# A change to a kernel

A Trainium2 kernel in Tile for eight cores. Each change is traced through the code before it is run; then its result is given, and at the end why.

## The inputs

From the reference program:

~~~python
D_MODEL = 1024
BATCH = 1
SEQ = 2048
DEPTH = 1
GRID_W = 64
CTX_LEN = 256
N_MIXERS = 2
N_A_LAYERS = (DEPTH + N_MIXERS - 1) // N_MIXERS
N_B_LAYERS = DEPTH // N_MIXERS
EPS = 1e-6
HG_EXPAND = 128
HG_HEADS = D_MODEL // HG_EXPAND
HG_DK = HG_EXPAND
HG_DV = D_MODEL // HG_HEADS
HG_F = HG_HEADS * HG_DK
CHUNK = 64
D_RNN = D_MODEL
LRU_BLOCKS = 4
LRU_BW = D_RNN // LRU_BLOCKS
LRU_CONV_W = 4
LRU_C = 8.0
D_FF = 2816
FFN_CONV_W = 3
kernel_name = "hybrid_hgrn2_rglru_convffn_prefix_dit"
_drawn_inputs = setup_float32
def setup_float32(seed: int = 0) -> dict:
    key = jax.random.key(0)
    ks = iter(jax.random.split(key, 32))
    nrm = lambda shape, s: jax.random.normal(next(ks), shape, jnp.float32) * s
    D = D_MODEL
    a0 = jax.random.uniform(next(ks), (N_B_LAYERS, 2, D_RNN), jnp.float32, 0.9, 0.999)
    sig = a0 ** (1.0 / LRU_C)
    lam = jnp.log(sig) - jnp.log1p(-sig)
    return {
        "x": nrm((BATCH, SEQ, D), 1.0),
        "c": nrm((BATCH, D), 1.0),
        "ctx": nrm((BATCH, CTX_LEN, D), 1.0),
        "c_ctx": nrm((D,), 1.0),
        "w_ada": nrm((DEPTH, D, 6 * D), D ** -0.5),
        "b_ada": nrm((DEPTH, 6 * D), 0.02),
        "norm_g": 1.0 + nrm((DEPTH, 2, D), 0.02),
        "hg_w_in": nrm((N_A_LAYERS, D, 5 * D), D ** -0.5),
        "hg_lb_logits": nrm((N_A_LAYERS + 1, 2, HG_F), 0.1),
        "hg_gnorm": 1.0 + nrm((N_A_LAYERS, HG_DV), 0.02),
        "hg_w_out": nrm((N_A_LAYERS, D, D), D ** -0.5),
        "lru_w_in": nrm((N_B_LAYERS, D, 2 * D_RNN), D ** -0.5),
        "lru_conv_w": nrm((N_B_LAYERS, LRU_CONV_W, D_RNN), LRU_CONV_W ** -0.5),
        "lru_conv_b": nrm((N_B_LAYERS, D_RNN), 0.02),
        "lru_wa": nrm((N_B_LAYERS, 2, LRU_BLOCKS, LRU_BW, LRU_BW), LRU_BW ** -0.5),
        "lru_ba": nrm((N_B_LAYERS, 2, D_RNN), 0.02),
        "lru_wx": nrm((N_B_LAYERS, 2, LRU_BLOCKS, LRU_BW, LRU_BW), LRU_BW ** -0.5),
        "lru_bx": nrm((N_B_LAYERS, 2, D_RNN), 0.02),
        "lru_lambda": lam,
        "lru_w_out": nrm((N_B_LAYERS, D_RNN, D), D_RNN ** -0.5),
        "ffn_w_up": nrm((DEPTH, D, 2 * D_FF), D ** -0.5),
        "ffn_conv_w": nrm((DEPTH, FFN_CONV_W, 2 * D_FF), FFN_CONV_W ** -0.5),
        "ffn_conv_b": nrm((DEPTH, 2 * D_FF), 0.02),
        "ffn_w_down": nrm((DEPTH, D_FF, D), D_FF ** -0.5),
        "final_g": 1.0 + nrm((D,), 0.02),
    }
def setup_float32(seed=0):
    import zlib
    import numpy as np
    out = dict(_drawn_inputs(seed))
    spreads = {}
    factors = {'ctx': 8.0,
     'c_ctx': 6.804,
     'norm_g': 3.368,
     'hg_lb_logits': 8.0,
     'hg_gnorm': 4.748,
     'ffn_conv_b': 5.261,
     'final_g': 2.82}
    for name, (base, spread) in spreads.items():
        noise = np.random.default_rng([zlib.crc32(name.encode()), seed]).standard_normal(out[name].shape)
        drawn = base * np.exp(spread * noise) if base else spread * noise
        out[name] = __import__('jax').numpy.asarray(drawn.astype(out[name].dtype))
    for name, factor in factors.items():
        out[name] = (out[name] * factor).astype(out[name].dtype)
    return out
def setup_inputs():
    return {k: jnp.asarray(v).astype(jnp.bfloat16) for k, v in setup_float32(0).items()}
~~~

## The kernel

This version passes the check below. Parts that the changes do not touch are left out, as marked.

~~~python
import numpy as np
from contextlib import ExitStack
from concourse import mybir
import concourse.bass as bass
from concourse.libnrt import PhysicalAddress, get_dma_mask_from_physical
from concourse.replica_groups import logical_to_physical_core_id
from concourse.masks import make_identity
AF = mybir.ActivationFunctionType
ALU = mybir.AluOpType
F32 = mybir.dt.float32
BF = mybir.dt.bfloat16
U16 = mybir.dt.uint16
D = 1024
KT = 8
NB = 4
C = 64
FF = 2816
NF = 22
EPS = 1e-6
GROUPS = [list(range(8))]
O_WOUT = 0
O_Q0 = 16384
O_OSRC = 40960
O_XT = 49280
O_HB = 53440
O_HC = 78016
O_WIN = 90304
O_Q1 = 53440
O_Q2 = 78016
O_ST = 100544
O_Q3 = 100544
O_WDN = 121024
O_TMP = 159424
O_WADA = 188448
O_H2 = 166080
O_AV = 170240
O_LAT = 40960
O_CT = 189760
FG = [(0, 6), (6, 6), (12, 5), (17, 5)]
BO = (0, -1, 1, 2, 3)
LNEXP = "natural_log_exp_and_others"
def input_shard_spec():
    return {}
def kernel(tc, ins, outs):
    nc = tc.nc
    pe, act, dve, pool, sp = nc.tensor, nc.scalar, nc.vector, nc.gpsimd, nc.sync
    out = outs[0]
    es = ExitStack()
    with es:
        def spool(name, bufs=1, **kw):
            return es.enter_context(tc.sbuf_pool(name=name, bufs=bufs, **kw))
# ... lines 52 to 54 left out
        class Reg:
            def __init__(self, base):
                self.o = base
            def tile(self, shape, dt, name):
                n = 1
                for q in shape[1:]:
                    n *= q
                n *= 2 if dt in (BF, U16) else 4
                n = (n + 31) // 32 * 32
                t = mp.tile(shape, dt, name=name, offset=self.o, bufs=1, tag=name)
                self.o += n
                return t
        class Rot:
            def __init__(self, base, specs, bufs=2):
                self.m, self.nb = {}, {}
                for nm, nb, *bf in specs:
                    self.m[nm] = (base, nb)
                    self.nb[nm] = bf[0] if bf else bufs
                    base += nb * self.nb[nm]
                self.end = base
            def tile(self, shape, dt, name, tag=None):
                o, nb = self.m[tag or name]
                return mp.tile(shape, dt, name=name, offset=o, bufs=self.nb[tag or name],
                               tag="rot_" + (tag or name))
        ident = cst.tile([128, 128], BF, name="ident")
        make_identity(nc, ident[:])
        ones = cst.tile([128, 128], BF, name="ones")
        pool.memset(ones[:], 1.0)
        epst = cst.tile([128, 1], F32, name="epst")
        pool.memset(epst[:], EPS)
        half = cst.tile([128, 1], F32, name="half")
        pool.memset(half[:], -0.5)
        DDPOOL = True
# ... lines 88 to 92 left out
        xt = ep.tile([128, 2, D], BF, name="xt")
# ... lines 94 to 97 left out
        vc = cst.tile([16, 128], BF, name="vc")
        act.dma_start(out=vc[0:8, :], in_=ins["c"].rearrange("o (k p) -> (o k) p", p=128))
        act.dma_start(out=vc[8:16, :], in_=ins["c_ctx"].rearrange("(k p) -> k p", p=128))
        wada = epw.tile([128, KT, 256], BF, name="wada")
        wadb = epw.tile([128, KT, 512], BF, name="wadb")
        wada_v = ins["w_ada"][0].rearrange("(k p) n -> p k n", p=128)
        act.dma_start(out=wada[:], in_=wada_v[:, :, bass.ds(apid * 256, 256)])
        ct = ep.tile([32, D], BF, name="ct")
        sp.dma_start(out=ct[:], in_=ins["ctx"][0].rearrange("(r t) d -> r t d", r=8)[bass.ds(pid, 1), :, :]
                     .rearrange("o t d -> (o t) d"))
        win = wr.tile([128, KT, 5, 128], BF, name="win")
        win_v = ins["hg_w_in"][0].rearrange("(k p) (s h n) -> s p k h n", p=128, s=5, h=8)
        def load_win(s):
            return sp.dma_start(out=win[:, :, s, :],
                                in_=win_v[s][:, :, bass.ds(pid, 1), :].rearrange("p k o n -> p k (o n)"))
        load_win(1)
        load_win(2)
        v1 = cst.tile([80, 128], BF, name="v1")
        sp.dma_start(out=v1[0:16, :], in_=ins["norm_g"][0].rearrange("s (k p) -> (s k) p", p=128))
        sp.dma_start(out=v1[16:64, :], in_=ins["b_ada"].rearrange("o (k p) -> (o k) p", p=128))
        sp.dma_start(out=v1[68:69, :], in_=ins["hg_gnorm"][:, :])
        load_win(3)
        lbv = ins["hg_lb_logits"].rearrange("a e (h p) -> h (a e) p", p=128)
        sp.dma_start(out=v1[64:68, :], in_=lbv[bass.ds(pid, 1), :, :].rearrange("o a p -> (o a) p"))
        ps_es = ExitStack()
        pp = ps_es.enter_context(tc.psum_pool(name="pp", bufs=1))
        def after(dmas, inst):
            for d_ in dmas:
                tc.add_manual_dep(d_.ins, inst.ins.name,
                                  mybir.DependencyInfo(mybir.DependencyClass.Sync, mybir.DependencyReason.DATA),
                                  reason="order of the loads")
        act.preload_act_table_set(LNEXP)
        cps = pp.tile([128, 16], BF, name="cps", tag="tp", bufs=1)
        pe.transpose(cps[:], vc[:], ident[0:16, 0:16])
        cf = cst.tile([128, 16], F32, name="cf")
        dve.tensor_copy(out=cf[:], in_=cps[:])
        ce = cst.tile([128, 16], F32, name="ce")
# ... lines 135 to 137 left out
        csil = cst.tile([128, 16], BF, name="csil")
        dve.tensor_tensor(out=csil[:], in0=cf[:], in1=ce[:], op=ALU.mult)
        cs_v = csil[:].rearrange("p (s k) -> p k s", s=2)
        sq = ep.tile([128, D], BF, name="sq")
        sq2 = ep.tile([128, D], BF, name="sq2")
        ss = cst.tile([128, 3], F32, name="ss")
        rs = cst.tile([128, 3], F32, name="rs")
        xs = ep.tile([128, 2, D], BF, name="xs")
        cs = ep.tile([32, D], BF, name="cs")
        hs = ep.tile([128, NB, KT, C], BF, name="hs")
        hcs = ep.tile([128, KT, 32], BF, name="hcs")
        def norm_col(i, n):
            act.activation(out=rs[0:n, i:i + 1], in_=ss[0:n, i:i + 1], func=AF.Ln, scale=1.0 / D, bias=epst[0:n, :])
            act.activation(out=rs[0:n, i:i + 1], in_=rs[0:n, i:i + 1], func=AF.Exp, scale=-0.5)
        for i in range(2):
# ... lines 153 to 159 left out
            t = pp.tile([128, KT, 128], BF, name=f"xps{i}", tag="xp", bufs=1)
# ... lines 161 to 168 left out
        cxps = pp.tile([128, KT, 32], BF, name="cxps", tag="xp", bufs=1)
# ... lines 170 to 172 left out
        vps = pp.tile([128, 80], BF, name="vps", tag="tp", bufs=1)
        pe.transpose(vps[:, 0:69], v1[0:69, :], ident[0:69, 0:69])
        vec = cst.tile([128, 80], F32, name="vec")
        dve.tensor_copy(out=vec[:, 0:69], in_=vps[:, 0:69])
        gainv = vec[:, 68:69]
        msend = cst.tile([128, 6, 2], F32, name="msend")
        mrec1 = cst.tile([128, 8, 2, 2], F32, name="mrec1")
        mrec2 = cst.tile([128, 8, 4, 2], F32, name="mrec2")
        mps = pp.tile([128, 6, 2], F32, name="mps", tag="pj", bufs=4)
# ... lines 182 to 191 left out
        hb = [hp.tile([128, KT, 8, C], BF, name=f"hb{j}") for j in range(3)]
        hc = hp.tile([128, KT, 8, 32], BF, name="hc")
        hb.append(hp.tile([128, KT, 8, C], BF, name="hb3"))
# ... lines 195 to 202 left out
        shb = cst.tile([128, 2, KT], BF, name="shb")
        a1 = cst.tile([128, 2, KT], F32, name="a1")
# ... lines 205 to 209 left out
        after([load_win(s) for s in (0, 4)], a1i)
        after([sp.dma_start(out=wadb[:], in_=wada_v[:, :, bass.ds(pid * 512 + 2048, 512)])], a1i)
        xl = eq.tile([128, 2, D], BF, name="xl")
        sp.dma_start(out=xl[:], in_=ins["x"][0].rearrange("(r i p) d -> r p i d", r=8, p=128)[bass.ds(pid, 1)]
                     .rearrange("o p i d -> p (o i) d"))
        xh = eq.tile([2, D], BF, name="xh")
        sp.dma_start(out=xh[0:1, :], in_=ins["x"][0][bass.ds((pid * 256 + 2047) % 2048, 1), :])
        sp.dma_start(out=xh[1:2, :], in_=ins["x"][0][bass.ds((pid * 256 + 256) % 2048, 1), :])
# ... lines 218 to 221 left out
        hm = cst.tile([128, 2], F32, name="hm")
        after([sp.dma_start(out=hm[:], in_=hmd[bass.ds(pid, 1), :, :].rearrange("o p t -> p (o t)"))], a1i)
        cw = cst.tile([88, 2, 128], BF, name="cw")
        cwv = ins["ffn_conv_w"][0].rearrange("t (m p) -> t m p", p=128)
        after([sp.dma_start(out=cw[0:44, 0, :], in_=cwv[0])], a1i)
        after([sp.dma_start(out=cw[44:88, 0, :], in_=cwv[1])], a1i)
        after([sp.dma_start(out=cw[0:44, 1, :], in_=cwv[2])], a1i)
        after([sp.dma_start(out=cw[44:88, 1, :], in_=ins["ffn_conv_b"][0].rearrange("(m p) -> m p", p=128))], a1i)
        fgb = cst.tile([128, D], BF, name="fgb")
        after([sp.dma_start(out=fgb[:], in_=ins["final_g"][:].partition_broadcast(128))], a1i)
        wout = Reg(O_WOUT).tile([128, KT, D], BF, name="wout")
        wout_v = ins["hg_w_out"][0].rearrange("(k p) n -> p k n", p=128)
        wup_v = ins["ffn_w_up"][0].rearrange("(k p) (s n) -> p s k n", p=128, s=2)
        wupq = [Reg(o).tile([128, 2, KT, n * 128], BF, name=f"wup{i}") for i, (o, (f0, n)) in
                enumerate(zip((O_Q0, O_Q1, O_Q2, O_Q3), FG))]
        wdn = Reg(O_WDN).tile([128, NF, D], BF, name="wdn")
        wdn_v = ins["ffn_w_down"][0].rearrange("(k p) n -> p k n", p=128)
        def load_up(i):
            f0, n = FG[i]
            r = []
            for s_ in range(2):
                for k in range(0, KT, 4):
                    r.append(sp.dma_start(out=wupq[i][:, s_, k:k + 4, :], in_=wup_v[:, s_, k:k + 4, f0 * 128:(f0 + n) * 128]))
            return r
        lm = cst.tile([128, 8], F32, name="lm")
# ... lines 247 to 251 left out
        lb = cst.tile([128, 2], F32, name="lb")
        omlb = cst.tile([128, 2], F32, name="omlb")
        nomlb = cst.tile([128, 2], F32, name="nomlb")
# ... lines 255 to 259 left out
        scm = Reg(O_OSRC + 6144).tile([128, 512], BF, name="scm")
# ... lines 261 to 263 left out
        for d in range(2):
            mt = cst.tile([128, 4, 128], BF, name=f"msk{d}")
# ... lines 266 to 284 left out
        E0 = cst.tile([128, 2, 36], F32, name="E0")
        E1T = cst.tile([128, 2, 36], F32, name="E1T")
        GAM = cst.tile([128, 2, 36], F32, name="GAM")
        vt = [st.tile([128, 2, 128], BF, name="vc_t")] + [st.tile([128, 4, 128], BF, name=f"vt{j}") for j in range(NB)]
        E1 = [[None] * NB for _ in range(2)]
        sbf = st.tile([128, 2, 32, 128], BF, name="sbf")
        sT = [[st.tile([128, 4, 128], BF, name=f"sT{d}{i}") for i in range(2)] for d in range(2)]
        kel = [kelr.tile([128, 512], BF, name=f"kel{d}") for d in range(2)]
# ... lines 293 to 297 left out
        g1 = cst.tile([128, KT], F32, name="g1")
        sh2 = cst.tile([128, KT], F32, name="sh2")
        a2 = cst.tile([128, KT], F32, name="a2")
        g2 = cst.tile([128, KT], F32, name="g2")
        cwt = cst.tile([128, 4, 44], F32, name="cwt")
        xT = Reg(O_XT).tile([128, KT, 258], BF, name="xT")
        g2d = Reg(O_WADA + 4096).tile([128, KT, 128], BF, name="g2d")
        g2b = cst.tile([128, D], BF, name="g2b")
        LT = {}
        def qg_mm():
            bps2 = LT["b"] = pp.tile([128, 8], F32, name="bps2", tag="xp", bufs=1)
            for s, col in ((0, 0), (4, 4)):
                for k in range(KT):
                    pe.matmul(bps2[:, col:col + 1], lhsT=win[:, k, s, :], rhs=shb[:, 0, k:k + 1],
                              start=(k == 0), stop=(k == KT - 1))
        def qg_scale():
            for s, col in ((0, 0), (4, 4)):
                dve.tensor_copy(out=biv[:, col:col + 1], in_=LT["b"][:, col:col + 1])
                for k in range(KT):
                    dve.tensor_scalar(out=win[:, k, s, :], in0=win[:, k, s, :], scalar1=a1[:, 0, k:k + 1], scalar2=None,
                                      op0=ALU.mult)
        def mods_late():
            mps2 = LT["m"] = pp.tile([128, 6, 2], F32, name="mps2", tag="xp", bufs=1)
            for m in range(2, 6):
                for k in range(KT):
                    pe.matmul(mps2[:, m, :], lhsT=wadb[:, k, (m - 2) * 128:(m - 1) * 128], rhs=cs_v[:, k, :],
                              start=(k == 0), stop=(k == KT - 1))
        def mods_send():
            dve.tensor_copy(out=msend[:, 2:6, :], in_=LT["m"][:, 2:6, :])
            with tc.collective(replica_groups=GROUPS, shared_outs=[mrec2[:]], sems=1, stream="m") as cc:
                inc = cc.remote_dma_broadcast_einops(mrec2[:], msend[:, 2:6, :], remote_sem=cc.sems[0],
                                                     repeat="R P M F -> S P R M F")
                cc.wait_inc(cc.sems[0], inc, acquire=[mrec2[:]])
        def g2_vec():
            m2 = mrec2[:].rearrange("p r m s -> p (r m) s")
            dve.tensor_tensor(out=g1[:], in0=m2[:, 0:8, 0], in1=vec[:, 32:40], op=ALU.add)
            dve.tensor_tensor(out=sh2[:], in0=m2[:, 8:16, 0], in1=vec[:, 40:48], op=ALU.add)
            dve.tensor_tensor(out=a2[:], in0=m2[:, 16:24, 0], in1=vec[:, 48:56], op=ALU.add)
            dve.scalar_tensor_tensor(out=a2[:], in0=a2[:], scalar=1.0, in1=vec[:, 8:16], op0=ALU.add, op1=ALU.mult)
            dve.tensor_tensor(out=g2[:], in0=m2[:, 24:32, 0], in1=vec[:, 56:64], op=ALU.add)
            for k in range(KT):
                dve.tensor_scalar(out=g2d[:, k, :], in0=ident[:], scalar1=g2[:, k:k + 1], scalar2=None, op0=ALU.mult)
        def g2_mm(hh):
            t = LT["g", hh] = pp.tile([128, 512], F32, name="g2p", tag="xp", bufs=1)
            pe.matmul(t[:], lhsT=ones[:], rhs=g2d[:, 4 * hh:4 * hh + 4, :], start=True, stop=True)
        def g2_cp(hh):
            dve.tensor_copy(out=g2b[:, hh * 512:hh * 512 + 512], in_=LT["g", hh][:])
        def x_t(i):
            t = LT["x", i] = pp.tile([128, KT, 128], BF, name="xtp", tag="xp", bufs=1)
            for k in range(KT):
                pe.transpose(t[:, k, :], xl[:, i, k * 128:(k + 1) * 128], ident[:])
        def x_tc(i):
            dve.tensor_copy(out=xT[:, :, 1 + 128 * i:129 + 128 * i], in_=LT["x", i][:])
        def x_halo():
            t = LT["h"] = pp.tile([128, KT, 2], BF, name="xtp2", tag="tp", bufs=1)
            for k in range(KT):
                pe.transpose(t[:, k, :], xh[:, k * 128:(k + 1) * 128], ident[0:2, 0:2])
        def x_halo_c():
            dve.tensor_copy(out=xT[:, :, 0:258:257], in_=LT["h"][:])
        def conv_vec(i):
            t = LT["c", i] = pp.tile([128, 88], BF, name="cwp", tag="tp", bufs=1)
            pe.transpose(t[:], cw[:, i, :], ident[0:88, 0:88])
        def conv_vec_c(i):
            dve.tensor_copy(out=cwt[:, 2 * i:2 * i + 2, :].rearrange("p a m -> p (a m)"), in_=LT["c", i][:])
        ms = es.enter_context(ExitStack())
        ms.enter_context(tc.manual_schedule(engines={mybir.EngineType.Activation, mybir.EngineType.PE,
                                                     mybir.EngineType.DVE, mybir.EngineType.Pool}))
        bps = pp.tile([128, 8], F32, name="bps", tag="pj", bufs=4)
        biv = cst.tile([128, 8], F32, name="biv")
        def bias_col(s, which, col):
            for k in range(KT):
                pe.matmul(bps[:, col:col + 1], lhsT=win[:, k, s, :], rhs=shb[:, which, k:k + 1],
                          start=(k == 0), stop=(k == KT - 1))
        wc = Reg(O_OSRC).tile([128, KT, 3, 128], BF, name="wc")
# ... lines 372 to 376 left out
        for k in range(KT):
            act.mul(out=wc[:, k, 0:2, :], in_=win[:, k, 1:3, :], mul=a1[:, 1, k:k + 1])
            dve.tensor_scalar(out=win[:, k, 1:3, :], in0=win[:, k, 1:3, :], scalar1=a1[:, 0, k:k + 1], scalar2=None,
                              op0=ALU.mult)
        vbp = pp.tile([1, 2, 128], F32, name="vbp", tag="tp", bufs=1)
        vbr = cst.tile([1, 2, 128], BF, name="vbr")
# ... lines 383 to 386 left out
        for k in range(KT):
            pool.tensor_scalar(out=wc[:, k, 2, :], in0=win[:, k, 3, :], scalar1=a1[:, 1, k:k + 1], scalar2=0.0,
                               op0=ALU.mult, op1=ALU.add)
            dve.tensor_scalar(out=win[:, k, 3, :], in0=win[:, k, 3, :], scalar1=a1[:, 0, k:k + 1], scalar2=None,
                              op0=ALU.mult)
        after([sp.dma_start(out=wout[:, k:k + 4, :], in_=wout_v[:, k:k + 4, :]) for k in (0, 4)], a1i)
        after(load_up(0), a1i)
        pos = lambda b, d: (0 if d == 0 else 32) if b < 0 else (4 + 8 * b if d == 0 else 8 * b)
        ops = []
        GRP = ((0, -1), (1, 2), (3,))
        NPH = 2 * len(GRP) + 2
        grp_of = {b: i for i, g_ in enumerate(GRP) for b in g_}
        res = {"pj": 4, "tp": 1, "u": 1, "xp": 1, "sg": 6, "kk": 4, "bb": 3, "e2": 2, "kec": 2, "q_": 2, "S0": 5, "S1": 5,
               "ktf": 3}
        class Op:
            def __init__(self, eng, cost, fn, deps=(), acq=None, rel=(), ph=None, ready=0.0, bias=0.0):
                self.eng, self.cost, self.fn, self.deps = eng, cost, fn, [d_ for d_ in deps if d_ is not None]
                self.acq, self.rel, self.ph, self.ready, self.bias = acq, list(rel), ph, ready, bias
                self.readers = 0
                for o in self.rel:
                    o.readers += 1
                self.end = None
                ops.append(self)
        BOL = [(b, d) for b in BO for d in range(2)]
        ARR = {0: 26.0, -1: 27.6, 1: 30.6, 2: 33.6, 3: 36.5}
        T = {}
        M, SGO, KKO, LNO, SCO, DDO, E0O, E2O, EEO, KEO, TPO, KTO = ({} for _ in range(12))
        VO, VCO, UO, GMO = {}, {}, {}, {}
        SB_O = {}
        def w_of(b, d):
            return (lambda k: wc[:, k, d, :]) if b < 0 else (lambda k: win[:, k, 1 + d, :])
        def dims(b):
            n = 256 if b < 0 else 512
            return n, n // C
        def mm512(key, name, w, h, n=512):
            ps = pp.tile([128, 512], F32, name=name, tag="pj", bufs=4)
            for k in range(KT):
                pe.matmul(ps[:, 0:n], lhsT=w(k), rhs=h[:, k, :, :], start=(k == 0), stop=(k == KT - 1))
            T[key] = ps
        def f_m(b, d):
            mm512(("z", b, d), "zps", w_of(b, d), hc if b < 0 else hb[b], dims(b)[0])
        def f_s(b, d):
            n = dims(b)[0]
            sg = T["sg", b, d] = tmp.tile([128, 512], F32, name="sg")
            bc = (5 if b < 0 else 1) + d
            act.activation(out=sg[:, 0:n], in_=T["z", b, d][:, 0:n], func=AF.Sigmoid, bias=biv[:, bc:bc + 1])
        def f_kk(b, d):
            n = dims(b)[0]
            kk = T["kk", b, d] = kkr.tile([128, 512], BF, name="kk")
            pool.tensor_scalar(out=kk[:, 0:n], in0=T["sg", b, d][:, 0:n], scalar1=nomlb[:, d:d + 1],
                               scalar2=omlb[:, d:d + 1], op0=ALU.mult, op1=ALU.add)
        def f_ln(b, d):
            n = dims(b)[0]
            sg = T["sg", b, d]
            act.activation(out=sg[:, 0:n], in_=sg[:, 0:n], func=AF.Ln, scale=omlb[:, d:d + 1], bias=lb[:, d:d + 1])
        def f_scan(b, d):
            n = dims(b)[0]
            lf = T["sg", b, d]
            bb = T["bb", b, d] = tmp.tile([128, 512], F32, name="bb")
            r = slice(None, None, 1 if d == 0 else -1)
            dve.tensor_tensor_scan(out=bb[:, 0:n][:, r], data0=scm[:, 0:n], data1=lf[:, 0:n][:, r], initial=0.0,
                                   op0=ALU.mult, op1=ALU.add)
        def views(b, d):
            n, nch = dims(b)
            ref, last = (C // 2, C - 1) if d == 0 else (C - 1 - C // 2, 0)
            return (T["bb", b, d][:, 0:n].rearrange("p (c t) -> p c t", t=C),
                    T["sg", b, d][:, 0:n].rearrange("p (c t) -> p c t", t=C), ref, last, nch)
        def f_dd(b, d):
            b3, d3, ref, last, nch = views(b, d)
            pool.tensor_tensor(out=d3, in0=b3, in1=b3[:, :, ref:ref + 1].to_broadcast([128, nch, C]), op=ALU.subtract)
        def f_e0(b, d):
            b3, d3, ref, last, nch = views(b, d)
            act.activation(out=E0[:, d, pos(b, d):pos(b, d) + nch], in_=b3[:, :, ref], func=AF.Exp)
        def f_e2(b, d):
            b3, d3, ref, last, nch = views(b, d)
            n = dims(b)[0]
            e2 = T["e2", b, d] = tmp.tile([128, 512], BF, name="e2")
            act.activation(out=e2[:, 0:n], in_=T["sg", b, d][:, 0:n], func=AF.Exp, scale=-1.0)
            act.activation(out=E1T[:, d, pos(b, d):pos(b, d) + nch], in_=d3[:, :, last], func=AF.Exp)
        def f_ee(b, d):
            ee = E1[d][b] = st.tile([128, 512], BF, name=f"qe_{d}_{b}")
            act.activation(out=ee[:], in_=T["sg", b, d][:], func=AF.Exp)
        def f_ke(b, d):
            n = dims(b)[0]
            ke = st.tile([128, 512], BF, name=f"ke_{d}_{b}") if b >= 0 else tmp.tile([128, 256], BF, name="kec")
            dve.tensor_tensor(out=ke[:, 0:n], in0=T["kk", b, d][:, 0:n], in1=T["e2", b, d][:, 0:n], op=ALU.mult)
            T["ke", b, d] = ke
        def f_tp(b, d):
            tp = T["tp", b, d] = pp.tile([128, 4, 128], BF, name="tp", tag="tp", bufs=1)
            for i in range(dims(b)[0] // 128):
                pe.transpose(tp[:, i, :], T["ke", b, d][:, i * 128:(i + 1) * 128], ident[:])
        def f_kt(b, d, eng):
            n4 = dims(b)[0] // 128
            if d == 0:
                kt = mp.tile([128, 4, 128], BF, name=f"kt_{d}_{b}", tag="ktf", bufs=3, offset=ktf)
            else:
                kt = st.tile([128, n4, 128], BF, name=f"kt_{d}_{b}")
            (dve.tensor_copy if eng == "DVE" else act.copy)(out=kt[:, 0:n4, :], in_=T["tp", b, d][:, 0:n4, :])
            T["kt", b, d] = kt
        def f_v(b):
            h = hc if b < 0 else hb[b]
            ps = pp.tile([128, 4, 128], F32, name="vps2", tag="pj", bufs=4)
            g = 4 if b < 0 else 2
            for i in range(dims(b)[0] // 128):
                pe.matmul(ps[:, i, :], lhsT=ones[0:1, :], rhs=vbr[0:1, 1 if b < 0 else 0, :], start=True, stop=False)
                for k in range(KT):
                    w = wc[:, k, 2, :] if b < 0 else win[:, k, 3, :]
                    pe.matmul(ps[:, i, :], lhsT=h[:, k, i * g:(i + 1) * g, :].rearrange("p r t -> p (r t)"), rhs=w,
                              start=False, stop=(k == KT - 1))
            T["v", b] = ps
        def f_vc(b):
            n4 = dims(b)[0] // 128
            act.copy(out=vt[b + 1][:, 0:n4, :], in_=T["v", b][:, 0:n4, :])
        def f_u(b, d):
            ue = pp.tile([128, 4, 128], F32, name="ue", tag="ue")
            uo = pp.tile([128, 4, 128], F32, name="uo", tag="uo")
            kt, v_ = T["kt", b, d], vt[b + 1]
            for i in range(dims(b)[1] // 2):
                pe.matmul(ue[:, i, :], lhsT=kt[0:64, i, :], rhs=v_[0:64, i, :], start=True, stop=True)
                pe.matmul(uo[:, i, :], lhsT=kt[64:128, i, :], rhs=v_[64:128, i, :], start=True, stop=True)
            T["u", b, d] = (ue, uo)
        def f_gam(b, d):
            lo, hi = pos(b, d), pos(b, d) + dims(b)[1]
            step = -1 if d == 0 else 1
            if b < 0:
                lo, hi = (lo + 1, hi) if d == 0 else (lo, hi - 1)
            dve.tensor_tensor(out=GAM[:, d, lo:hi], in0=E0[:, d, lo:hi], in1=E1T[:, d, lo + step:hi + step], op=ALU.mult)
        def f_sbf(b, d, c, eng, prev):
            p = pos(b, d) + c
            step = -1 if d == 0 else 1
            o, i = sbf[:, d, b * 8 + c, :], T["S", prev][:]
            if eng == "Pool":
                pool.tensor_scalar(out=o, in0=i, scalar1=E1T[:, d, p + step:p + step + 1], scalar2=E0[:, d, p:p + 1],
                                   op0=ALU.mult, op1=ALU.mult)
            elif eng == "ACT":
                act.mul(out=o, in_=i, mul=GAM[:, d, p:p + 1])
            else:
                dve.tensor_scalar(out=o, in0=i, scalar1=GAM[:, d, p:p + 1], scalar2=None, op0=ALU.mult)
        def f_st(b, d, c, prev, key):
            u = T["u", b, d][c % 2][:, c // 2, :]
            s2 = T["S", key] = mp.tile([128, 128], F32, name="S", tag=f"S{d}", bufs=5, offset=O_ST + 2560 * d)
            if prev is None:
                dve.tensor_copy(out=s2[:], in_=u)
            else:
                p = pos(b, d) + c
                dve.scalar_tensor_tensor(out=s2[:], in0=T["S", prev][:], scalar=GAM[:, d, p:p + 1], in1=u,
                                         op0=ALU.mult, op1=ALU.add)
        def f_q(b):
            mm512(("q", b), "qps", lambda k: win[:, k, 0, :], hb[b])
        def f_qs(b):
            sg = T["qs", b] = tmp.tile([128, 512], BF, name="sgq", tag="sg")
            act.activation(out=sg[:], in_=T["q", b][:], func=AF.Sigmoid, bias=biv[:, 0:1])
        def f_qq(b):
            q_ = T["q_", b] = tmp.tile([128, 512], BF, name="q_")
            dve.scalar_tensor_tensor(out=q_[:], in0=T["q", b][:], scalar=biv[:, 0:1], in1=T["qs", b][:], op0=ALU.add,
                                     op1=ALU.mult)
        def f_qe(b, d):
            dve.tensor_tensor(out=E1[d][b][:], in0=E1[d][b][:], in1=T["q_", b][:], op=ALU.mult)
        def f_g(b):
            mm512(("g", b), "gps", lambda k: win[:, k, 4, :], hb[b])
        def f_gs(b):
            sg = T["gs", b] = tmp.tile([128, 512], BF, name="sgg", tag="sg")
            act.activation(out=sg[:], in_=T["g", b][:], func=AF.Sigmoid, bias=biv[:, 4:5])
        def f_gg(b):
            g_ = T["gg", b] = st.tile([128, 512], BF, name=f"g_{b}")
            dve.scalar_tensor_tensor(out=g_[:], in0=T["g", b][:], scalar=biv[:, 4:5], in1=T["gs", b][:], op0=ALU.add,
                                     op1=ALU.mult)
        c3 = lambda t_: t_[:].rearrange("p (c t) -> p c t", t=C)
        def f_kel(b, d):
            ea = 0 if d == 0 else 32
            pool.tensor_copy(out=c3(kel[d])[:, :, ea:ea + 32], in_=c3(T["ke", b, d])[:, :, ea:ea + 32])
        def f_sc(b, d):
            sc = T["sc", b, d] = pp.tile([128, 4, 128], F32, name="sc", tag="pj", bufs=4)
            ea, la = (0, 32) if d == 0 else (32, 0)
            ke = T["ke", b, d]
            for i in range(4):
                o3 = sc[:, i, :].rearrange("p (c t) -> p c t", t=C)
                q3 = c3(E1[d][b])[:, 2 * i:2 * i + 2, :]
                pe.matmul(o3[:, :, ea:ea + 32], lhsT=kel[d][:, i * 128:(i + 1) * 128], rhs=q3[:, :, ea:ea + 32],
                          start=True, stop=True)
                pe.matmul(o3[:, :, la:la + 32], lhsT=ke[:, i * 128:(i + 1) * 128], rhs=q3[:, :, la:la + 32],
                          start=True, stop=True)
        def f_mk(b, d, it):
            dve.copy_predicated(out=sT[d][it % 2][:], mask=msk[d][:].bitcast(U16), data=T["sc", b, d][:])
        def f_o(b, it):
            op = T["o", b] = pp.tile([128, 512], F32, name="op", tag="pj", bufs=4)
            for i in range(4):
                sl = op[:, i * 128:(i + 1) * 128]
                pe.matmul(sl, lhsT=vt[b + 1][:, i, :], rhs=sT[0][it % 2][:, i, :], start=True, stop=False)
                pe.matmul(sl, lhsT=vt[b + 1][:, i, :], rhs=sT[1][it % 2][:, i, :], start=False, stop=False)
                for c in (2 * i, 2 * i + 1):
                    for d in range(2):
                        pe.matmul(op[:, c * C:(c + 1) * C], lhsT=sbf[:, d, b * 8 + c, :],
                                  rhs=E1[d][b][:, c * C:(c + 1) * C], start=False, stop=(c % 2 == 1 and d == 1))
        def f_sq(b):
            sq_ = T["osq", b] = tmp.tile([128, 512], BF, name="osq", tag="q_")
            act.activation(out=sq_[:], in_=T["o", b][:], func=AF.Square)
        def f_ms(b):
            m_ = T["ms", b] = pp.tile([128, 512], F32, name="ms", tag="xp", bufs=1)
            pe.matmul(m_[:], lhsT=ones[:], rhs=T["osq", b][:], start=True, stop=True)
        def f_rl(b):
            rr = T["rr", b] = tmp.tile([128, 512], F32, name="orr", tag="bb")
            act.activation(out=rr[:], in_=T["ms", b][:], func=AF.Ln, scale=1.0 / 128, bias=epst[:])
        def f_re(b):
            rb = T["rb", b] = tmp.tile([128, 512], BF, name="orb", tag="e2")
            act.activation(out=rb[:], in_=T["rr", b][:], func=AF.Exp, scale=-0.5)
        def f_gr(b):
            gr = T["gr", b] = kkr.tile([128, 512], BF, name="ogr", tag="kk")
            dve.tensor_tensor(out=gr[:], in0=T["gg", b][:], in1=T["rb", b][:], op=ALU.mult)
        def f_os(b):
            if "osrc" not in T:
                osrc = T["osrc"] = osr.tile([128, 8, 258], BF, name="osrc")
                pool.memset(osrc[:, 0, 0:1], 0.0)
                pool.memset(osrc[:, 7, 257:258], 0.0)
            osrc = T["osrc"]
            dve.scalar_tensor_tensor(out=osrc[:, 2 * b:2 * b + 2, 1:257], in0=T["o", b][:].rearrange("p (s t) -> p s t", s=2),
                                     scalar=gainv, in1=T["gr", b][:].rearrange("p (s t) -> p s t", s=2), op0=ALU.mult,
                                     op1=ALU.mult)
        from functools import partial as P_
        for b, d in BOL:
            hf = 0.5 if b < 0 else 1.0
            gi_ = grp_of[b]
            i = (b, d)
            m = M[i] = Op("PE", 2.0 * hf, P_(f_m, b, d), [M[b_, d_] for b_, d_ in BOL if grp_of[b_] < gi_], acq="pj",
                          ready=ARR[b])
            s = SGO[i] = Op("ACT", .1 + .47 * hf, P_(f_s, b, d), [m], acq="sg", rel=[m], ph=2 * gi_)
            kk = KKO[i] = Op("Pool", .05 + .5 * hf, P_(f_kk, b, d), [s], acq="kk")
            ln = LNO[i] = Op("ACT", .2 + .5 * hf, P_(f_ln, b, d), [s, kk], ph=2 * gi_ + 1)
            sc = SCO[i] = Op("DVE", .05 + 1.08 * hf, P_(f_scan, b, d), [ln], acq="bb")
            dd = DDO[i] = Op("Pool", .05 + 1.1 * hf, P_(f_dd, b, d), [sc], rel=[])
            e0 = E0O[i] = Op("ACT", .1, P_(f_e0, b, d), [sc], rel=[sc], ph=2 * gi_ + 1)
            dd.rel.append(sc)
            sc.readers += 1
            e2 = E2O[i] = Op("ACT", .2 + .44 * hf, P_(f_e2, b, d), [dd], acq="e2", rel=[s], ph=2 * gi_ + 1)
            if b >= 0:
                EEO[i] = Op("ACT", .52, P_(f_ee, b, d), [dd], rel=[s], ph=2 * gi_ + 1)
            ke = KEO[i] = Op("DVE", .08 + .26 * hf, P_(f_ke, b, d), [e2, kk], rel=[kk, e2], acq="kec" if b < 0 else None)
            tp_ = TPO[i] = Op("PE", .27 * hf, P_(f_tp, b, d), [ke], acq="tp", rel=[ke] if b < 0 else [])
            KTO[i] = Op(("ACT", "DVE"), (.5 * hf, .05 + .28 * hf), P_(f_kt, b, d), [tp_], rel=[tp_], acq="ktf" if d == 0 else None)
            if d == 1:
                v = VO[b] = Op("PE", 3.3 * hf, P_(f_v, b), acq="pj", ready=ARR[b])
                VCO[b] = Op("ACT", .48 * hf, P_(f_vc, b), [v], rel=[v])
        qw = Op("PE", .5, qg_mm, [VO[1]], acq="xp")
        qws = [Op("DVE", 2.6, qg_scale, [qw], rel=[qw])]
        def chain(b, d, prev, slot):
            i = (b, d)
            u = UO[i] = Op("PE", .4 if b >= 0 else .2, P_(f_u, b, d), [KTO[i], VCO[b], slot], acq="u",
                           rel=[KTO[i]] if d == 0 else [])
            pb = None if b < 0 else ((b - 1 if b > 0 else -1) if d == 0 else (b + 1 if b < 3 else -1))
            gm = Op("DVE", .08, P_(f_gam, b, d), [E0O[i], E2O[i]] + ([E2O[pb, d]] if pb is not None else []))
            for n_, c in enumerate(range(dims(b)[1]) if d == 0 else range(dims(b)[1] - 1, -1, -1)):
                po = SB_O.get(prev)
                lastc = (b, d, c) in ((NB - 1, 0, 7), (0, 1, 0))
# ... lines 640 to 643 left out
                if b >= 0:
                    SBF_O[b, d].append(Op(("Pool", "ACT", "DVE"), (.42, .3, .2), P_(f_sbf, b, d, c, prev=prev), [gm, po],
                                          rel=[po]))
                prev = key
            return prev
        SBF_O = {(b, d): [] for b in range(NB) for d in range(2)}
        lk = [None, None]
        for b in (-1, 0, 1, 2, 3):
            lk[0] = chain(b, 0, lk[0], None)
        for b in (-1, 3, 2, 1, 0):
            lk[1] = chain(b, 1, lk[1], None)
        QO, QE, GO, GG = {}, {}, {}, {}
        allm = list(M.values())
        for b in (3, 2, 1, 0):
            q = QO[b] = Op("PE", 2.0, P_(f_q, b), allm + qws + list(VCO.values()), acq="pj")
            qs = Op("ACT", .57, P_(f_qs, b), [q], acq="sg", ph=NPH - 2)
            qq = Op("DVE", .66, P_(f_qq, b), [qs], acq="q_", rel=[q, qs])
            for d in range(2):
                QE[b, d] = Op("DVE", .34, P_(f_qe, b, d), [qq, EEO[b, d]], rel=[qq])
        for b in (3, 2, 1, 0):
            g = GO[b] = Op("PE", 2.0, P_(f_g, b), allm + qws + list(VCO.values()), acq="pj")
            gs = Op("ACT", .57, P_(f_gs, b), [g], acq="sg", ph=NPH - 2)
            GG[b] = Op("DVE", .66, P_(f_gg, b), [gs], rel=[g, gs])
        SCR, MK, OO, FIN = {}, {}, {}, {}
        allg = list(GO.values()) + list(QO.values())
        for it, b in enumerate((3, 2, 1, 0)):
            for d in range(2):
                kl = Op("Pool", .34, P_(f_kel, b, d), [KEO[b, d], SCR.get((b + 1, d))])
                sc = SCR[b, d] = Op("PE", .5, P_(f_sc, b, d), [kl, QE[b, d], OO.get(b + 2)], acq="pj")
                MK[b, d] = Op("DVE", .6, P_(f_mk, b, d, it), [sc, OO.get(b + 2)], rel=[sc])
            o = OO[b] = Op("PE", 1.7, P_(f_o, b, it), [MK[b, 0], MK[b, 1], VCO[b]] + SBF_O[b, 0] + SBF_O[b, 1] + allg
                           + list(QE.values()), acq="pj")
            sq_ = Op("ACT", .48, P_(f_sq, b), [o], acq="q_", ph=NPH - 1)
            ms_ = Op("PE", .27, P_(f_ms, b), [sq_], acq="xp", rel=[sq_])
            rl = Op("ACT", .57, P_(f_rl, b), [ms_], acq="bb", rel=[ms_], ph=NPH - 1)
            re = Op("ACT", .52, P_(f_re, b), [rl], acq="e2", rel=[rl], ph=NPH - 1)
            gr = Op("DVE", .34, P_(f_gr, b), [re, GG[b]], acq="kk", rel=[re])
            FIN[b] = Op("DVE", .66, P_(f_os, b), [gr], rel=[gr, o])
        mo = Op("PE", .8, mods_late, acq="xp", bias=100, ready=48.0)
        mod = Op("DVE", .1, mods_send, [mo], rel=[mo], bias=100)
        mod = Op("CC", 7.0, lambda: None, [mod])
        xo = None
        for i in range(2):
            xo = Op("PE", .9, P_(x_t, i), [mo, xo], acq="xp", ready=47.0, bias=-200)
            xo = Op("DVE", .6, P_(x_tc, i), [xo], rel=[xo], bias=-200)
        xo = Op("PE", .3, x_halo, [mo, xo], acq="tp", ready=47.0, bias=-200)
        xo = Op("DVE", .1, x_halo_c, [xo], rel=[xo], bias=-200)
        for i in range(2):
            xo = Op("PE", .1, P_(conv_vec, i), [mo, xo], acq="tp", ready=47.0, bias=-200)
            xo = Op("DVE", .2, P_(conv_vec_c, i), [xo], rel=[xo], bias=-200)
        go = Op("DVE", 1.7, g2_vec, [mod], bias=-300)
        for i in range(2):
            gp = Op("PE", .25, P_(g2_mm, i), [go], acq="xp", bias=-300)
            go = Op("DVE", .6, P_(g2_cp, i), [gp], rel=[gp], bias=-300)
        succ = {o: [] for o in ops}
# ... lines 699 to 705 left out
        def rank(o, memo={}):
            if id(o) not in memo:
                memo[id(o)] = cmin(o) + .12 + max([rank(x) for x in succ[o]], default=0.0)
            return memo[id(o)]
        for o in ops:
            o.pri = rank(o) + o.bias
        now, phase = 25.0, 0
        free = {"PE": 25.0, "ACT": 25.0, "DVE": 25.0, "Pool": 25.0, "CC": 0.0}
        todo = list(ops)
        releases = []
        nph = [sum(1 for o in ops if o.ph == i) for i in range(NPH)]
        LAT = .12
        while todo:
# ... lines 719 to 721 left out
            did = False
            cand = [o for o in todo if o.ready <= now + 1e-9 and all(d_.end is not None and d_.end + LAT <= now + 1e-9
                                                                     for d_ in o.deps)]
            cand.sort(key=lambda o: -o.pri)
            for o in cand:
                engs = o.eng if isinstance(o.eng, tuple) else (o.eng,)
                costs = o.cost if isinstance(o.cost, tuple) else (o.cost,)
                for e_, c_ in zip(engs, costs):
                    if free[e_] > now + 1e-9 or (o.acq and res[o.acq] == 0):
                        continue
                    if o.ph is not None and o.ph != phase:
                        continue
                    if len(engs) > 1:
# ... lines 735 to 746 left out
                    did = True
                    if o.ph is not None:
                        nph[o.ph] -= 1
                        if nph[o.ph] == 0 and phase < NPH - 1:
# ... lines 751 to 755 left out
            if not did:
                nxt = [f for f in free.values() if f > now + 1e-9] + [r[0] for r in releases if r[0] > now + 1e-9]
                nxt += [o.ready for o in todo if o.ready > now + 1e-9]
                nxt += [o.end + LAT for o in ops if o.end is not None and o.end + LAT > now + 1e-9]
                assert nxt, (res, phase, [(o.eng, o.fn.func.__name__, o.fn.args) for o in todo[:30] if hasattr(o.fn, 'func')])
                now = min(nxt)
        wt = pp.tile([128, 512], F32, name="warm0", tag="xp", bufs=1)
# ... lines 763 to 768 left out
        oT = osr.tile([128, 8, 258], BF, name="oT")
# ... lines 770 to 777 left out
        for k in range(0, NF, 4):
            n_ = min(4, NF - k)
            wdl.append(sp.dma_start(out=wdn[:, k:k + n_, :], in_=wdn_v[:, k:k + n_, :]))
        after(wdl, a2a)
        ps_es.close()
        ps_es2 = ExitStack()
        pq = ps_es2.enter_context(tc.psum_pool(name="pq", bufs=1))
        avr = Reg(O_AV)
        ctr = Reg(O_CT)
        latT = avr.tile([128, KT, 258], F32, name="latT")
        sqt = ctr.tile([128, KT, 258], BF, name="sqt")
        r2 = ctr.tile([128, 258], F32, name="r2")
        h2 = Reg(O_H2).tile([128, KT, 258], BF, name="h2")
        identf = cst.tile([128, 128], F32, name="identf")
        dve.tensor_copy(out=identf[:], in_=ident[:])
        lat = Reg(O_LAT).tile([128, 2, D], F32, name="lat")
        av = Reg(O_AV + 8256).tile([128, NF, 256], BF, name="av")
        ft = Rot(O_CT, [("t10", 1024), ("t11", 1024), ("t20", 1024), ("t21", 1024), ("t30", 512), ("t31", 512), ("sl", 512)])
        allr = Reg(O_Q0).tile([128, 2, 2, 8, 512], BF, name="allr")
        UP = {}
        def warm(n_):
            t = pq.tile([128, 512], F32, name="warm", tag="dp", bufs=2)
            for _ in range(n_):
                pe.matmul(t[:], lhsT=ones[:], rhs=wout[:, 0, 0:512], start=True, stop=True)
        def up_new(f, s):
            UP[f, s] = pq.tile([128, 258], F32, name="up", tag="up", bufs=5)
        def up_mm(f, s, k):
            gi = max(i for i in range(4) if FG[i][0] <= f)
            fl = f - FG[gi][0]
            pe.matmul(UP[f, s][:], lhsT=wupq[gi][:, s, k, fl * 128:(fl + 1) * 128], rhs=h2[:, k, :],
                      start=(k == 0), stop=(k == KT - 1))
        def conv(f):
            uu = []
            for s in range(2):
                m = s * NF + f
                up = UP[f, s]
                t1 = ft.tile([128, 256], F32, name="t1", tag=f"t1{s}")
                act.activation(out=t1[:], in_=up[:, 1:257], func=AF.Identity, scale=cwt[:, 1, m:m + 1], bias=cwt[:, 3, m:m + 1])
                t2 = ft.tile([128, 256], F32, name="t2", tag=f"t2{s}")
                dve.scalar_tensor_tensor(out=t2[:], in0=up[:, 0:256], scalar=cwt[:, 0, m:m + 1], in1=t1[:], op0=ALU.mult, op1=ALU.add)
                t3 = ft.tile([128, 256], BF, name="t3", tag=f"t3{s}")
                dve.scalar_tensor_tensor(out=t3[:], in0=up[:, 2:258], scalar=cwt[:, 2, m:m + 1], in1=t2[:], op0=ALU.mult, op1=ALU.add)
                uu.append(t3)
            sl = ft.tile([128, 256], BF, name="sl")
            act.activation(out=sl[:], in_=uu[0][:], func=AF.Silu)
            pool.tensor_tensor(out=av[:, f, :], in0=sl[:], in1=uu[1][:], op=ALU.mult)
        with tc.manual_schedule(engines={mybir.EngineType.PE, mybir.EngineType.Activation, mybir.EngineType.DVE}):
            msp = pq.tile([128, 258], F32, name="msp", tag="mi")
            def ms_mm(m):
                pe.matmul(msp[:], lhsT=ones[:], rhs=sqt[:, m, :], start=(m == 0), stop=(m == KT - 1))
            for m in range(KT):
                yp = pq.tile([128, 258], F32, name="yp", tag="up", bufs=5)
# ... lines 830 to 844 left out
            for m in range(KT):
                hx = mp.tile([128, 258], F32, name="hx", offset=O_CT + 6144, bufs=2)
                dve.scalar_tensor_tensor(out=hx[:], in0=latT[:, m, :], scalar=a2[:, m:m + 1], in1=r2[:],
                                         op0=ALU.mult, op1=ALU.mult)
                act.activation(out=h2[:, m, :], in_=hx[:], func=AF.Identity, bias=sh2[:, m:m + 1])
                pool.tensor_tensor(out=h2[:, m, 0:258:257], in0=h2[:, m, 0:258:257], in1=hm[:], op=ALU.mult)
                for f in range(2):
                    for s in range(2):
                        up_mm(f, s, m)
            conv(0)
            conv(1)
        def lat_tr(i, hh):
            t = pq.tile([128, 4, 128], F32, name="ltp", tag="mi")
            for k in range(4):
                pe.transpose(t[:, k, :], latT[:, hh * 4 + k, 1 + i * 128:129 + i * 128], identf[:])
            act.activation(out=lat[:, i, hh * 512:hh * 512 + 512], in_=t[:].rearrange("p k n -> p (k n)"), func=AF.Copy)
        ms2 = es.enter_context(ExitStack())
        ms2.enter_context(tc.manual_schedule(engines={mybir.EngineType.PE}))
        for f in range(2, NF):
            for s in range(2):
                up_new(f, s)
                for k in range(KT):
                    up_mm(f, s, k)
            conv(f)
            if 7 <= f < 15:
                for i in range(2):
                    pool.memset(allr[:, i, (f - 7) // 4, (f - 7) % 4 * 2:(f - 7) % 4 * 2 + 2, :].bitcast(F32), 0.0)
            if 5 <= f < 9:
                lat_tr((f - 5) // 2, (f - 5) % 2)
        ms2.close()
        l2r = Reg(O_WOUT)
        def to_rank0(i, hh, res):
            dst = allr[:, i, :, :] if hh is None else allr[:, i, hh, :, :]
            with tc.collective(replica_groups=GROUPS, shared_outs=[dst], sems=1, stream=f"o{i}{hh}") as cc:
                for arm in tc.SwitchCoreId([mybir.EngineType.Pool]):
                    r = arm.logical % 8
                    phys = [logical_to_physical_core_id(arm.logical - r + x, arm.node_id_4) for x in range(8)]
                    masks = [get_dma_mask_from_physical(p_, phys[0]) for p_ in phys]
                    home = PhysicalAddress.from_phys(phys[0])
                    cc.remote_dma(dst[:, r, :], res, remote_sem=cc.sems[0], pid=home.pnc, routing_id=home.rid,
                                  dma_engine_mask=masks[r])
                    if r == 0:
                        cc.wait_inc(cc.sems[0], sum(bin(m_).count("1") for m_ in masks), acquire=[dst])
        for i in range(2):
            l2 = l2r.tile([128, D], F32, name=f"l2_{i}")
            junk = l2r.tile([128, D], BF, name=f"junk{i}")
            fs = cst.tile([128, 4], F32, name=f"fs{i}")
            cols = ((0, 512), (512, 1024)) if i == 0 else ((0, 512), (512, 768), (768, 1024))
            for n_, (c0, c1) in enumerate(cols):
                dp = pq.tile([128, 512], F32, name="dp", tag="dp", bufs=2)
# ... lines 895 to 900 left out
            for n_ in range(1, len(cols)):
                pool.tensor_tensor(out=fs[:, 0:1], in0=fs[:, 0:1], in1=fs[:, n_:n_ + 1], op=ALU.add)
            pool.tensor_scalar(out=fs[:, 0:1], in0=fs[:, 0:1], scalar1=1.0 / D, scalar2=EPS, op0=ALU.mult, op1=ALU.add)
            pool.tensor_tensor(out=fs[:, 0:1], in0=fs[:, 0:1], in1=half[:], op=ALU.pow)
            for hh in range(2):
                res = l2r.tile([128, 512], BF, name=f"res{i}{hh}")
                hs_ = slice(hh * 512, hh * 512 + 512)
                dve.scalar_tensor_tensor(out=res[:], in0=l2[:, hs_], scalar=fs[:, 0:1], in1=fgb[:, hs_], op0=ALU.mult, op1=ALU.mult)
                to_rank0(i, hh, res[:])
                sp.dma_start(out=out[0].rearrange("(r i p) d -> i p r d", r=8, p=128)[i][:, :, hs_], in_=allr[:, i, hh])
        ps_es2.close()
~~~

## The check

Each version is built for the chip and then run in the instruction-level simulator with its race detector on. The run must end, and the outputs must be finite and agree with the reference within bounds. A version can fail by a data race, a semaphore race, a deadlock, NaN or inf, wrong values, a read of memory that it has not written, or a refusal by the build. The simulator fills memory that was never written with NaN and refuses most reads of bytes that still belong to an earlier tile. Tile gives a tile its slot at its first write; tiles of one tag take their slots in the order in which the code first writes them, while other ready work may be reordered; a deadlock over slots is found when the kernel is built. The race detector takes semaphore waits and drains, with what follows from them, as order. Queue order serves between TensorE's matmuls and transposes, except in the row-tile case below; on another engine it does not order a compute instruction's write after an earlier compute instruction's read, whatever the distance. It also counts as data races, when nothing orders them, two engines on one PSUM bank and 32-partition quadrant, reads included; two matmuls from different row tiles of one tiling mode into one bank and quadrant; and two Pool instructions in which different Q7 cores both read or both write the same 16 partitions, the cores being counted from each operand's start partition. A wait on an engine's compute instruction covers its earlier compute instructions. Most reads of SBUF or PSUM bytes last written under another tensor's name are refused, padding included.

## Change 1, to the kernel above

~~~diff
--- before.py
+++ after.py
@@ -793,7 +793,7 @@
         lat = Reg(O_LAT).tile([128, 2, D], F32, name="lat")
         av = Reg(O_AV + 8256).tile([128, NF, 256], BF, name="av")
         ft = Rot(O_CT, [("t10", 1024), ("t11", 1024), ("t20", 1024), ("t21", 1024), ("t30", 512), ("t31", 512), ("sl", 512)])
-        allr = Reg(O_Q0).tile([128, 2, 2, 8, 512], BF, name="allr")
+        allr = [Reg(o).tile([128, 2, 8, 512], BF, name=f"allr{i}") for i, o in enumerate((O_Q0, O_Q1))]
         UP = {}
         def warm(n_):
             t = pq.tile([128, 512], F32, name="warm", tag="dp", bufs=2)
@@ -859,22 +859,22 @@
                 pe.transpose(t[:, k, :], latT[:, hh * 4 + k, 1 + i * 128:129 + i * 128], identf[:])
             act.activation(out=lat[:, i, hh * 512:hh * 512 + 512], in_=t[:].rearrange("p k n -> p (k n)"), func=AF.Copy)
         ms2 = es.enter_context(ExitStack())
-        ms2.enter_context(tc.manual_schedule(engines={mybir.EngineType.PE}))
+        ms2.enter_context(tc.manual_schedule(engines={mybir.EngineType.PE, mybir.EngineType.Pool}))
         for f in range(2, NF):
             for s in range(2):
                 up_new(f, s)
                 for k in range(KT):
                     up_mm(f, s, k)
             conv(f)
-            if 7 <= f < 15:
-                for i in range(2):
-                    pool.memset(allr[:, i, (f - 7) // 4, (f - 7) % 4 * 2:(f - 7) % 4 * 2 + 2, :].bitcast(F32), 0.0)
+            for i, f0 in ((0, 7), (1, 13)):
+                if f0 <= f < f0 + 4:
+                    pool.memset(allr[i][:, (f - f0) // 2, (f - f0) % 2 * 4:(f - f0) % 2 * 4 + 4, :].bitcast(F32), 0.0)
             if 5 <= f < 9:
                 lat_tr((f - 5) // 2, (f - 5) % 2)
         ms2.close()
         l2r = Reg(O_WOUT)
         def to_rank0(i, hh, res):
-            dst = allr[:, i, :, :] if hh is None else allr[:, i, hh, :, :]
+            dst = allr[i][:, hh, :, :]
             with tc.collective(replica_groups=GROUPS, shared_outs=[dst], sems=1, stream=f"o{i}{hh}") as cc:
                 for arm in tc.SwitchCoreId([mybir.EngineType.Pool]):
                     r = arm.logical % 8
@@ -907,5 +907,5 @@
                 hs_ = slice(hh * 512, hh * 512 + 512)
                 dve.scalar_tensor_tensor(out=res[:], in0=l2[:, hs_], scalar=fs[:, 0:1], in1=fgb[:, hs_], op0=ALU.mult, op1=ALU.mult)
                 to_rank0(i, hh, res[:])
-                sp.dma_start(out=out[0].rearrange("(r i p) d -> i p r d", r=8, p=128)[i][:, :, hs_], in_=allr[:, i, hh])
+                sp.dma_start(out=out[0].rearrange("(r i p) d -> i p r d", r=8, p=128)[i][:, :, hs_], in_=allr[i][:, hh])
         ps_es2.close()
~~~

### Trace

1. The diff, hunk by hunk.
 - Hunk 1: `allr`, one BF tile `[128, 2, 2, 8, 512]` at `O_Q0`, becomes a list of two tiles `[128, 2, 8, 512]`, `allr0` at `O_Q0` and `allr1` at `O_Q1`.
 - Hunk 2: the second manual schedule also fixes the Pool order. The zero fills move to f = 7..10 for i = 0 and f = 13..16 for i = 1, with four rows of 512 per fill. `dst` in `to_rank0` becomes `allr[i][:, hh, :, :]`, and the `hh is None` branch goes.
 - Hunk 3: the DMA to `out` reads `allr[i][:, hh]`.
 - No PSUM tag, bank or semaphore count is altered.

2. Bytes of the tiles. The old tile is 2\*2\*8\*512\*2 = 32768 bytes, at 16384..49152. Each new one is 2\*8\*512\*2 = 16384 bytes: `allr0` at 16384..32768 and `allr1` at 53440..69824.
 - `wupq[0]` is 2\*8\*768\*2 = 24576 bytes, at 16384..40960, and covers `allr0`.
 - `wupq[1]` has the same size, at 53440..78016, and covers `allr1`.
 - `hb0` to `hb2` presumably sit at `O_HB` = 53440, where `wupq[1]` followed them already.
 - `lat` is 2\*1024\*4 = 8192 bytes, at 40960..49152. The old `allr` overlapped it exactly; neither new tile does.
 - `xT` is 8\*258\*2 = 4128 bytes, at 49280..53408, which ends 32 bytes below `allr1`.
 - The `l2r` tiles run from 0: 4096 + 2048 + 1024 + 1024 for i = 0 and the same for i = 1, ending at 16384, just where `allr0` starts.
 - `h2`, `latT`, `av` and `ft` lie at 166080 and above, `wdn` from 121024.
 No tile printed as live late shares bytes with either new tile, apart from the two weight quarters.

3. Does a fill destroy weights that are still to be read? `up_mm` picks `gi = max(i for i in range(4) if FG[i][0] <= f)`. f = 0..5 reads `wupq[0]`, f = 6..11 reads `wupq[1]`, f = 12 on reads the others. The first write of `allr0` is the fill at f = 7, after the last `wupq[0]` reads at f = 5. The first write of `allr1` is at f = 13, after f = 11. These are new tiles over old bytes, so the slot comes at the first write, once the old tile's accessors are done; that puts a wait on PE in front of each first fill. `warm` reads only `ones` and `wout`. The question closes on `for i, f0 in ((0, 7), (1, 13))`.

4. Do the fills cover the tiles? For i = 0:
 - f = 7: hh = 0//2 = 0, rows 0..4.
 - f = 8: hh = 0, rows 4..8.
 - f = 9: hh = 1, rows 0..4.
 - f = 10: hh = 1, rows 4..8.
 For i = 1 the same four run at f = 13, 14, 15, 16; f = 17 fails `f < f0 + 4`. All 2\*8\*512 elements are written under their own names. This matters on ranks 1..7, where nothing arrives but `sp.dma_start(... in_=allr[i][:, hh])` still reads. Each operand is `[128, 4, 512]` BF, cast to `[128, 4, 256]` F32; row starts are multiples of 1024 bytes from a 32-byte-aligned base, so fp32 alignment holds. GpSimd writes SBUF here, not PSUM. Covered.

5. Can the Pool order now deadlock? Between the two context lines the Pool sequence is the product of `conv(2)`, then that of each later f, with a fill behind the product at f = 7..10 and 13..16.
 - At f = 7 the fill waits for PE matmuls of f ≤ 5. Those need `up` slots (5), freed by the ACT and DVE reads in `conv` of earlier f, which need `ft` slots (2 each), freed by ACT and DVE reads and, for `t31` and `sl`, by Pool products of earlier f.
 - Every wait points to an earlier position in the program, so the fill at f = 7 never waits for the product at f = 8 behind it.
 - At f = 13 the fill waits for PE f ≤ 11, whose slots hang on products of f ≤ 10 or so, already ahead on Pool.
 - At f = 21 only the product remains.

6. A sharper form of the same suspicion: would a fill wait for `lat`? With the old address it would. `lat` is first written at f = 5, and its consumers come after the down projection, which needs every `av[:, f, :]`. A fixed Pool order would then put the products of f ≥ 8 behind a fill that waits for them. In the changed code `lat` starts at 40960 and `allr0` ends at 32768, so that edge is absent. The move of the buffer is what makes the fixed Pool order sound.

7. Pool work at the borders of the manual block. `conv(0)`, `conv(1)` and the halo products with `hm` come before it on a Pool that is not fixed. They wait on `h2`, `t3` and `sl` of their own trips, on the earlier load of `hm`, and, at the first write of `av`, on earlier tiles on its bytes. `conv(2)` needs the `sl` slot of `conv(0)`, an earlier instruction. The `fs` operations and the `SwitchCoreId` arms come after `ms2.close()`. None of them is needed by a trip of f. No reverse wait appears.

8. The collectives. `dst` is `[128, 8, 512]` and `dst[:, r, :]` is `[128, 512]`, matching `res`. The calls pass hh = 0 and 1 only, so the dropped `None` branch was unreachable. Offsets are the same constants on all eight cores, so a peer's address for rank 0 is right.
 - Can a remote write reach rank 0 before its zero fill or while PE still reads weights there? `dst` is declared in `shared_outs`, and a peer waits for the ready signal of the owner's collective. That collective follows the fills of this tile through the dependency on `dst`, and the fills follow the weight reads. Fills that come earlier do not weaken that chain.
 - Does the wait count change? `sum(bin(m_).count("1") for m_ in masks)` and `sems=1` per stream are untouched, and the streams `o00`..`o11` stay distinct.
 - Rank 0's wait for i = 0 sits on Pool before the `fs` work of i = 1. Peers' sends for i = 0 need no i = 1 result, so the wait is met.

9. The output DMA. `allr[i][:, hh]` is `[128, 8, 512]` and the destination `[i][:, :, hs_]` is p, r, 512. On rank 0 `acquire=[dst]` orders the arrival before it; elsewhere the fill does. i and hh select the same data as before, so values agree.

10. The race rules on Pool. Fills and products both start at partition 0 and span 128, so each Q7 core keeps its own 16 partitions; the Trainium skill assigns core k partitions 16k to 16k+15 (GPSIMD Engine Reference). The fills are disjoint from one another and from `av`, so no Pool pair shares written bytes. No wait was lost that another access used: the old wait on `lat` only protected the overlapped bytes.

11. Weighing. Lines 895 to 900, with the down projection, are left out; the diff does not touch them, and the new tiles have no bytes in common with `lat`, `l2`, `av` or `wdn`. The riskiest new access is the fill of `allr1` at f = 13 in a fixed Pool order over `wupq[1]`. It closes on `FG`, which ends that quarter at f = 11, and on the slot wait at the first write. No fault was found, and the forecast is a pass.

Verdict before the run: it passes the check (chance of passing: 90 in 100).

### Result

The version passed the check.

## Why change 1 passed

A near version deadlocked:

~~~text
concourse.bass_interp.DeadlockException: Deadlock detected!
Tile dp_3896 (needed by I-3897, InstMatmult from kernel.py::896) is waiting for a slot of tag 'dp' (without tag= or offset=, a tile's tag is its name) of pool 'pq' (bufs=2); all of that tag's slots are held by dp_2672, dp_2698.
Tile allr_1756 (needed by I-2178, InstMemset from kernel.py::871) is waiting for a slot of tag 'allr' (without tag= or offset=, a tile's tag is its name) of pool 'main' (bufs=1); live tiles on the bytes of that tag's free slots: lat_1754.
[cut]
~~~

From that version to this one:

~~~diff
--- before.py
+++ after.py
@@ -794,5 +794,5 @@
         av = Reg(O_AV + 8256).tile([128, NF, 256], BF, name="av")
         ft = Rot(O_CT, [("t10", 1024), ("t11", 1024), ("t20", 1024), ("t21", 1024), ("t30", 512), ("t31", 512), ("sl", 512)])
-        allr = Reg(O_Q0).tile([128, 2, 2, 8, 512], BF, name="allr")
+        allr = [Reg(o).tile([128, 2, 8, 512], BF, name=f"allr{i}") for i, o in enumerate((O_Q0, O_Q1))]
         UP = {}
         def warm(n_):
@@ -867,7 +867,7 @@
                     up_mm(f, s, k)
             conv(f)
-            if 7 <= f < 15:
-                for i in range(2):
-                    pool.memset(allr[:, i, (f - 7) // 4, (f - 7) % 4 * 2:(f - 7) % 4 * 2 + 2, :].bitcast(F32), 0.0)
+            for i, f0 in ((0, 7), (1, 13)):
+                if f0 <= f < f0 + 4:
+                    pool.memset(allr[i][:, (f - f0) // 2, (f - f0) % 2 * 4:(f - f0) % 2 * 4 + 4, :].bitcast(F32), 0.0)
             if 5 <= f < 9:
                 lat_tr((f - 5) // 2, (f - 5) % 2)
@@ -875,5 +875,5 @@
         l2r = Reg(O_WOUT)
         def to_rank0(i, hh, res):
-            dst = allr[:, i, :, :] if hh is None else allr[:, i, hh, :, :]
+            dst = allr[i][:, hh, :, :]
             with tc.collective(replica_groups=GROUPS, shared_outs=[dst], sems=1, stream=f"o{i}{hh}") as cc:
                 for arm in tc.SwitchCoreId([mybir.EngineType.Pool]):
@@ -908,4 +908,4 @@
                 dve.scalar_tensor_tensor(out=res[:], in0=l2[:, hs_], scalar=fs[:, 0:1], in1=fgb[:, hs_], op0=ALU.mult, op1=ALU.mult)
                 to_rank0(i, hh, res[:])
-                sp.dma_start(out=out[0].rearrange("(r i p) d -> i p r d", r=8, p=128)[i][:, :, hs_], in_=allr[:, i, hh])
+                sp.dma_start(out=out[0].rearrange("(r i p) d -> i p r d", r=8, p=128)[i][:, :, hs_], in_=allr[i][:, hh])
         ps_es2.close()
~~~

The place where this could most easily break is Pool's fixed order. Both versions run the `ms2` block under `manual_schedule(engines={mybir.EngineType.PE, mybir.EngineType.Pool})`, since that line is not in the diff between them. So each product `av[:, f, :]` stands behind the earlier fills.

In the near version `allr` took 32768 bytes at 16384..49152, over `lat` at 40960..49152. `lat` is first written at f = 5 and likely read only with the down projection (those lines are left out), which needs every `av`. The fill at f = 7 then waits for `lat`, and the products of f ≥ 8 stand behind it. The message names this: the memset of `allr_1756` waits on bytes of `lat_1754`, and `dp_3896` waits for the two `dp` slots. That the held `dp` tiles wait for `av` is likely; the message does not say.

The line that prevents it is `for i, o in enumerate((O_Q0, O_Q1))`: 16384..32768 and 53440..69824 miss `lat`. The fills wait only for weight quarters last read at f = 5 and f = 11, and they start at f = 7 and f = 13, so every wait points backwards. The original kernel overlapped `lat` too, but there Pool was not fixed, so products could pass a waiting fill.

The rules come from the code, the message and Tile's slot rule.

On a chip. No chip run of this version is shown, and a pass in the simulator leaves that open.

The trace in hindsight. The forecast was right. Step 6 decided it, and it described the near version's deadlock before it was shown; step 3 closed the weight reads. Step 1 miscounts: the schedule that gains Pool is the one opened by `ms2`, the third in the printed code, not the second. One step of the argument is false. Step 8 says "Rank 0's wait for i = 0 sits on Pool before the `fs` work of i = 1": by default `cc.wait_inc` executes nothing and holds no engine, so rank 0's later accesses to `dst` wait, not the `fs` work behind it on Pool. The conclusion stands without it. The byte sums of step 2 recount correctly. The reading of `lat` in step 6 leans on the left-out down projection; the near version's message supports it. The pass settles the open point of step 5, "or so", for this build.

To carry over. When an engine is added to a fixed schedule, check for each first write of a tile on that engine which live tile shares its bytes, and whether that tile's readers need later work on the same engine.
